# A change to a kernel

A Trainium2 kernel in raw Bass. Each change is traced through the code before it is run; then its result is given, and at the end why.

## The inputs

From the reference program:

~~~python
D_MODEL = 1024
BATCH = 1
SEQ = 256
DEPTH = 1
HEAD_DIM = 64
NSA_HEADS = 8
NSA_KV_HEADS = 2
NSA_GROUP = NSA_HEADS // NSA_KV_HEADS
SB_HEADS = 8
CMP_BLOCK = 32
CMP_STRIDE = 16
CMP_HIDDEN = HEAD_DIM
SEL_BLOCK = 64
SEL_TOPK = 16
WINDOW = 512
NSA_QBLOCK = 64
SB_QBLOCK = 128
N_BUCKETS = 32
MAX_DISTANCE = 128
D_FF = 4 * D_MODEL
EPS = 1e-6
FORCED_BONUS = 1e4
NEG_BLOCK = -1e9
NEG_LOGIT = -1e30
Q_A_W = NSA_HEADS * HEAD_DIM
KV_A_W = NSA_KV_HEADS * HEAD_DIM
GATE_A_W = NSA_HEADS * 3
SB_W = SB_HEADS * HEAD_DIM
IN_SPLITS = (Q_A_W, KV_A_W, KV_A_W, KV_A_W, KV_A_W, KV_A_W, KV_A_W, GATE_A_W, SB_W, SB_W, SB_W, D_MODEL, D_MODEL)
IN_WIDTH = Q_A_W + 6 * KV_A_W + GATE_A_W + 3 * SB_W + 2 * D_MODEL
MEM_LEN = 256
CHUNK = 128
SG_GROUPS = 8
SG_GROUP_DIM = 64
SG_WIDTH = SG_GROUPS * SG_GROUP_DIM
MLA_HEADS = 8
MLA_NOPE = 64
MLA_ROPE = 32
MLA_V = 64
MLA_QK = MLA_NOPE + MLA_ROPE
MLA_Q_RANK = 384
MLA_KV_RANK = 256
MLA_WIDTH = MLA_HEADS * MLA_V
MEM_HEADS = 4
COL_U = 0
def setup_inputs(seed=0):
    out = dict(first_inputs(seed))
    for name, value in second_inputs(seed + 1).items():
        if name != "x":
            out[name + "_2"] = value
    return out
def setup_inputs(seed=0):
    import zlib
    import numpy as np
    out = dict(_drawn_inputs(seed))
    spreads = {}
    factors = {'rel_bias': 3.27,
     'norm1_g': 8.0,
     'norm2_g': 5.325,
     'cmp_k_w1': 3.374,
     'cmp_k_w2': 3.211,
     'q_norm_g': 8.0,
     'k_norm_g': 8.0,
     'ffn1_norm_2': 2.901,
     'mix_norm_2': 2.846,
     'b_gate_2': 21.573,
     'sg_ln_g_2': 39.058,
     'sg_ln_b_2': 64.0,
     'mla_cq_norm_2': 8.0,
     'mla_ckv_norm_2': 8.0,
     'mla_q_norm_2': 8.0,
     'mla_k_norm_2': 8.0,
     'mem_norm_2': 8.0,
     'mem_q_norm_2': 8.0,
     'mem_k_norm_2': 8.0,
     'ffn2_norm_2': 10.623,
     'sg_b_2': 6.536}
    for name, (base, spread) in spreads.items():
        noise = np.random.default_rng([zlib.crc32(name.encode()), seed]).standard_normal(out[name].shape)
        drawn = base * np.exp(spread * noise) if base else spread * noise
        out[name] = __import__('jax').numpy.asarray(drawn.astype(out[name].dtype))
    for name, factor in factors.items():
        out[name] = (out[name] * factor).astype(out[name].dtype)
    return out
~~~

## The kernel

This version passes the check below. Parts that the changes do not touch are left out, as marked.

~~~python
from contextlib import ExitStack
import numpy as np
import concourse.bass as bass
from concourse import mybir
F32 = mybir.dt.float32
F32R = mybir.dt.float32r
I32 = mybir.dt.int32
ACT = mybir.ActivationFunctionType
ALU = mybir.AluOpType
AX = mybir.AxisListType
P = 128
T = 256
TT = T // P
D = 1024
KD = D // P
HD = 64
# ... lines 17 to 23 left out
CMP_STRIDE = 16
SLOT = 8
RAW_GATES = 4
MIX_BANKS = (3, 3, 4, 4, 5, 6)
# ... lines 28 to 34 stand in the diff
ADA_RING = 3
ADA_EARLY = 16
ADA_SB = (0, 2, 2, 2, 1, 2, 0, 0)
ADA_IN_KEYS, ADA_BEFORE_SB, ADA_IN_NSA, ADA_IN_UP, ADA_IN_MIX = 2, 5, (1, 3), (0, 2, 4), (0, 1, 2, 5, 6)
# ... lines 39 to 63 left out
def stream_chunks():
    out = []
    def stationary(name, cols, rows):
        for r in rows:
# ... lines 68 to 83 left out
    for b in range(4):
        stationary("w_in", span(b * HD, HD) + span((4 + b) * HD, HD), full)
# ... lines 86 to 91 left out
    for m in range(KD):
# ... lines 93 to 95 left out
        stationary("w_up_nsa", span(m * P), [span(b * HD, HD) + span((4 + b) * HD, HD) for b in range(4)])
# ... lines 97 to 124 left out
    for b in range(RAW_GATES):
        stationary("mla_w_ukv_2", span(2 * b * P, HD) + span((2 * b + 1) * P, HD), [span(0), span(P)])
        stationary("w_in_2", span(D_GATE + b * P), full)
    for k in range(2):
        for j in range(4):
            out.append(("mla_w_ukv_2", span(k * P), span(2 * j * P + HD, HD) + span((2 * j + 1) * P + HD, HD)))
# ... lines 131 to 161 left out
def shape_constants():
# ... lines 163 to 184 left out
    buckets = np.zeros((33, 512), np.float32)
    buckets[bucket, np.arange(512)] = dist >= 0
    buckets[32] = np.where(dist >= 0, 0, NEG)
# ... lines 188 to 198 left out
    sees = np.stack([i >= CMP_STRIDE * 2 - 1, i >= 0])
    return m, buckets, {"angle": angle, "phase": phase, "sees_a_block": sees, "eps": np.full((1, P), EPS)}
def plan_psum():
# ... lines 202 to 205 left out
    def turn(names, banks):
        for n, name in enumerate(names):
# ... lines 208 to 217 left out
    for m, b in enumerate(MIX_BANKS):
# ... lines 219 to 254 left out
def later_attn_names():
# ... lines 256 to 260 left out
    out += [f"ss_uq{h}" for h in range(8)]
    for b in range(RAW_GATES):
        out += [f"gate{b}", f"ss_uk{2 * b}", f"ss_uk{2 * b + 1}"]
    out += ["mla0"]
# ... lines 265 to 272 stand in the diff
def later_long_names():
    out = ["x1_ss", "x2_ss", "x3_ss"]
    out += [f"mlao{b}" for b in range(4)] + [f"memo{b}" for b in range(4)] + ["x4_ss"]
    return out
ROW_X, ROW_MEM, ROW_1, ROW_2, ROW_3, ROW_4 = range(6)
def build(nc, stream, ada, c_d, x_t, mem_t, cols_d, mats_d, buckets_d, table_d, pos_d, cmp_w2_d,
          cmp_pos_d, sg_w_d, sg_b_d, sg_ln_d, out_t):
    n_slots = stream.shape[0]
    where = plan_psum()
    with ExitStack() as ctx:
        def sb(name, shape, dt=F32):
            return ctx.enter_context(nc.sbuf_tensor(name, shape, dt))
        def sem(name):
            return ctx.enter_context(nc.semaphore(name))
        psum = [ctx.enter_context(nc.psum_tensor(f"bank{b}", [P, 512], F32)) for b in range(8)]
        rounded_view = {}
        def sb_split(name, shape):
            first = -(-nc.sbuf_base // 32) * 32
            t = sb(name, shape)
            rounded_view[t.name] = nc.alloc_sbuf_tensor_at(name + "_rounded", shape, F32R, offset=first)
            return t
        def R(ap):
            return bass.AP(rounded_view[ap.tensor.name], ap.offset, ap.ap)
# ... lines 296 to 302 left out
        ring = sb_split("ring", [P, RING * SLOT * P])
        rounded = sb_split("rounded", [P, HALVES * SLOT * P])
        ada_ring = sb("ada_ring", [P, ADA_RING, D])
        ada_acc = sb_split("ada_acc", [P, 2, D])
        mod = sb("mod", [P, 48])
        mats = sb_split("mats", [P, len(MATRICES), P])
        ident_rounded = sb("ident_rounded", [P, P], F32R)
        cols = sb("cols", [P, N_COLS])
        half_bias = sb("half_bias", [P, 24])
        x = sb("x", [P, KD, T])
        u_both = sb_split("u", [P, 2 * KD, T])
        u, u_lo = u_both[:, 0::2, :], u_both[:, 1::2, :]
        body = sb_split("body", [P, 64, T])
# ... lines 316 to 321 left out
        attn_a, attn_b = shared[:, 24:28, :], shared[:, 28:32, :]
# ... lines 323 to 326 left out
        attn_a_lo2, attn_c_lo2 = pair_q[:, 0:4, :], bias[:, 4:8, :]
        cmp_sb = attn_a[0:CMP_ROWS, 0, :].rearrange("p (w c) -> p w c", w=2)
        cmp_w2 = attn_a[:, 1, :].rearrange("p (w c) -> p w c", w=2)
# ... lines 330 to 332 left out
        squares = sb("squares", [P, SQ, T])
        log_ms = sb("log_ms", [P, T])
        rinv = sb("rinv", [P, 2, T])
        row_rinv = sb("row_rinv", [P, T])
        part = sb("part", [P, 2, T])
        mem_k = sb("mem_k", [P, 4, T])
        mem_v = sb("mem_v", [P, TT, 512])
        qa = sb("qa", [P, 4, T])
        kcat = sb_split("kcat", [P, 2, 528])
        attn_b_lo2 = flat(kcat[:, :, :])[:, 0:1024].rearrange("p (b t) -> p b t", t=T)
        vcat = sb("vcat", [P, TT, 2, 2, P])
        cmp_tanh = sb("cmp_tanh", [P, 2, 16])
        cmp_turned = sb("cmp_turned", [P, 2, 16])
# ... lines 346 to 353 stand in the diff
        gate_t = sb("gate_t", [P, 8, 6])
        sbw = flat(wide[:, 16:28, :]).rearrange("p (a b c) -> p a b c", a=2, b=4)
        logit = flat(wide[:, 24:32, :]).rearrange("p (a b) -> p a b", a=2)
        nsa_weights = [flat(wide[:, 28:32, :]), flat(wide[:, 16:20, :])]
# ... lines 358 to 362 left out
        sg_v = flat4(vcat[:, :, :, :, :])[:, 0:1024].rearrange("p (t c) -> p t c", t=TT)
        stats = sb("stats", [P, 2, 4, 6])
        turned = sb("turned", [P, 2, 2, 512])
# ... lines 366 to 370 left out
        pos_i = sb("pos_i", [P, T], I32)
        rope_n = row_squares[:, 0:4, :]
        rope = ada_ring[:, 0, :].rearrange("p (b t) -> p b t", t=T)
        sg_w = ada_ring[:, 1, :].rearrange("p (g t) -> p g t", t=P)
# ... lines 375 to 379 left out
        sg_stat = sb("sg_stat", [P, TT, 12])
        slot_full = [sem(f"slot_full{i}") for i in range(RING)]
        slot_used, slot_rounded, slot_split = sem("slot_used"), sem("slot_rounded"), sem("slot_split")
        slot_split_by_pool = sem("slot_split_by_pool")
        ada_full = [sem(f"ada_full{i}") for i in range(ADA_RING)]
        ada_early_full = [sem(f"ada_early_full{i}") for i in range(len(spare))]
        ada_summed = sem("ada_summed")
        bank_full = [sem(f"bank_full{b}") for b in range(8)]
        bank_free = [sem(f"bank_free{b}") for b in range(8)]
        loaded = {n: sem(f"loaded_{n}") for n in ("c", "x", "x_end", "mem", "mem_end", "mem_back", "cols", "mats", "bias_in", "small", "pos", "sg", "bias")}
        mem_stored, mem_summed = sem("mem_stored"), sem("mem_summed")
        bias_stored, bias_cmp_filled = sem("bias_stored"), sem("bias_cmp_filled")
        stored = sem("stored")
        c_tanh_ready = sem("c_tanh_ready")
        zeros_ready, lines_ready, sg_w_ready = sem("zeros_ready"), sem("lines_ready"), sem("sg_w_ready")
        squares_ready, k_squares_ready = sem("squares_ready"), sem("k_squares_ready")
        raw_rounded, raw_ready = sem("raw_rounded"), sem("raw_ready")
        row_squares_ready, row_rinv_ready = sem("row_squares_ready"), sem("row_rinv_ready")
        row_gathering, row_gathered = sem("row_gathering"), sem("row_gathered")
        rinv_ready, normed = sem("rinv_ready"), sem("normed")
        u_normed, u_rounded, u_ready = sem("u_normed"), sem("u_rounded"), sem("u_ready")
        mod_ready, half_bias_ready = sem("mod_ready"), sem("half_bias_ready")
        gate_t_ready, tanh_ready = sem("gate_t_ready"), sem("tanh_ready")
        cmp_tanh_ready, cmp_rinv_ready, cmp_k_ready = sem("cmp_tanh_ready"), sem("cmp_rinv_ready"), sem("cmp_k_ready")
        sb_log_ready, softplus_ready, sb_logits_ready = sem("sb_log_ready"), sem("softplus_ready"), sem("sb_logits_ready")
        logits_ready, weights_raw, weights_ready = sem("logits_ready"), sem("weights_raw"), sem("weights_ready")
        merged_raw, merged_rounded, merged_ready = sem("merged_raw"), sem("merged_rounded"), sem("merged_ready")
        silu_ready = sem("silu_ready")
        gate_scaled, half_copied = sem("gate_scaled"), sem("half_copied")
# ... lines 409 to 411 left out
            return KF - W1_WIDE + (0 if before == KF else 2 * KF2 - 2)
        mask_rounded = sem("mask_rounded")
        lines_cleared = sem("lines_cleared")
        hidden_raw, hidden_rounded, hidden_ready = sem("hidden_raw"), sem("hidden_rounded"), sem("hidden_ready")
# ... lines 416 to 422 stand in the diff
        act_step, dve_step = sem("act_step"), sem("dve_step")
        def full(eng, name):
            b, k = where[name]
            eng.wait_ge(bank_full[b], k + 1)
# ... lines 427 to 431 left out
        nth_split = {n: q for q, n in enumerate(split_slots)}
        first_of_pool = nth_split[next(i for i, c in enumerate(stream_chunks()) if c[0] == "w_in" and c[2] == span(C_MB)) // SLOT]
# ... lines 434 to 440 left out
        def ada_part(j):
            return slice(j * KD, (j + 1) * KD)
# ... lines 443 to 453 left out
        def bank(name):
            return psum[where[name][0]]
        def free(ins, name):
            ins.then_inc(bank_free[where[name][0]], 1)
        def mat(name):
            return mats[:, MAT[name], :]
        def col(name, i=0, rows=slice(0, P)):
            return cols[rows, AT[name] + i:AT[name] + i + 1]
# ... lines 462 to 468 left out
        def backwards(ap, last, n, by=1):
            (step, rows), *middle, (inner, _) = ap.ap
            return bass.AP(ap.tensor, ap.offset + last * inner, [[step, rows], *middle, [-by * inner, n]])
        LO, HI = slice(0, 64), slice(64, P)
# ... lines 473 to 476 left out
        def _(sp):
# ... lines 478 to 487 left out
            for half, name in ((slice(0, 4), "x"), (slice(4, 8), "x_end")):
                sp.dma_start(x[:, half, :], x_t[:, half, :]).then_inc(loaded[name], 16)
            sp.dma_start(c_row, c_d).then_inc(loaded["c"], 16)
            sp.dma_start(cols[:, :], cols_d).then_inc(loaded["cols"], 16)
            sp.dma_start(buckets, buckets_d).then_inc(loaded["bias_in"], 16)
            sp.dma_start(table[:, :], table_d).then_inc(loaded["bias_in"], 16)
# ... lines 494 to 497 left out
            for k in range(RING // 2, KD):
                load_ada_early(k)
                if k + 1 == KD:
                    sp.dma_start(mats[:, 1:, :], mats_d[:, 1:, :]).then_inc(loaded["mats"], 16)
                for n in (2 * k, 2 * k + 1):
                    load_again(n)
                if k == KD // 2:
                    for half, name in ((slice(0, 4), "mem"), (slice(4, 8), "mem_end")):
                        sp.dma_start(mem_n[:, half, :], mem_t[:, half, :]).then_inc(loaded[name], 16)
            for n in range(FIRST_SLOTS, 3 * RING):
                load_again(n)
            sp.dma_start(cmp_w2, cmp_w2_d).then_inc(loaded["small"], 16)
            for e, rr in enumerate((LO, HI)):
                sp.dma_start(kc_ext.rearrange("p w h t -> p (w h) t")[rr, :, T - e:T - e + 32],
                             cmp_pos_d[rr, :].unsqueeze(1).to_broadcast([HD, 4, 32])).then_inc(loaded["small"], 16)
            sp.dma_start(pos_i[:, :], pos_d).then_inc(loaded["pos"], 16)
# ... lines 514 to 526 left out
        def _(pe):
            at = {"chunk": 0, "owed": 0, "squares": 0}
            def mm(out, lhs, rhs, start=False, stop=False):
                return nc.tensor.matmul(out, lhs, rhs, start=start, stop=stop, skip_group_check=True)
            def claim(name):
                b, k = where[name]
                if k:
                    pe.wait_ge(bank_free[b], k)
                return psum[b]
            def done(ins, name):
                ins.then_inc(bank_full[where[name][0]], 1)
                slot_at[name] = max(at["chunk"] - 1, 0) // SLOT
# ... lines 539 to 675 left out
            pe.wait_ge(loaded["bias_in"], 32)
# ... lines 677 to 731 left out
            pe.wait_ge(loaded["mats"], 16)
# ... lines 733 to 736 left out
            pe.wait_ge(loaded["small"], 48)
# ... lines 738 to 881 left out
            pe.wait_ge(loaded["mem_back"], 32)
# ... lines 883 to 914 left out
            sum_squares("cq", "ones", 3)
            project("ckv1", KD, u_parts)
            project("kr", KD, u_parts)
            sum_squares("ckv", "ones", 2)
            project("qm0", KD, u_parts)
            project("qm1", KD, u_parts)
            sum_squares("qm0", "ones")
            project("qm2", KD, u_parts)
            sum_squares("qm1", "ones")
            project("qm3", KD, u_parts)
            sum_squares("qm2", "ones")
            evacuated(pe, "kr")
            done(mm(claim("kr_rot")[:, 0:T], mat("rotate"), kr[:, 0, :], True, True), "kr_rot")
            project_tokens(["sv0", "sv1"], KD, u_parts, 512, lambda: sum_squares("qm3", "ones"))
# ... lines 929 to 932 left out
            def sum_k_squares(b):
                for h in (2 * b, 2 * b + 1):
                    pe.wait_ge(k_squares_ready, h + 1)
                    done(mm(claim(f"ss_uk{h}")[:, 0:T], mat("ones"), k_squares[:, 2 * (h % 2) + b % 2, :], True, True),
# ... lines 937 to 947 left out
            def scores(i):
                if i < 8:
                    ps = claim(f"mla{i}")
                    mm(ps[:, 0:P], pair_q[:, i, 0:P], pair_k[:, i, 0:P], True)
                    done(mm(ps[:, P:384], pair_q[:, i, P:T], pair_k[:, i, :], stop=True), f"mla{i}")
                else:
# ... lines 954 to 956 left out
                    ps = claim(f"mem{h}")
                    mm(ps[:, 0:T], qa[:, h, 0:P], mem_k[:, h, :], True)
                    done(mm(ps[:, T:2 * T], qa[:, h, P:T], mem_k[:, h, :], stop=True), f"mem{h}")
            def turn(i):
                pe.wait_ge(weights_ready, 8 + i + 1)
                w = logit[:, 1 - i % 2, :]
                if i < 8:
                    ps = claim(f"mlat{i}")
                    for j in range(3):
                        ins = turn_block(ps, j * P, w[:, j * P:(j + 1) * P])
                    done(ins, f"mlat{i}")
                else:
                    ps = claim(f"memt{i - 8}")
# ... lines 970 to 973 left out
                    done(ins, f"memt{i - 8}")
# ... lines 975 to 978 left out
            def memory_values(h):
                w = turned[:, h % 2, 0, :]
                evacuated(pe, f"memt{h}")
                ps = claim(f"memo{h}")
                mm(ps[:, 0:T], mem_v[:, 0, h * P:(h + 1) * P], w[:, 0:T], True)
                done(mm(ps[:, 0:T], mem_v[:, 1, h * P:(h + 1) * P], w[:, T:2 * T], stop=True), f"memo{h}")
            for n in ("uv0", "uv1", "mem_v0", "mem_v1"):
                evacuated(pe, n)
            pe.wait_ge(normed, 16)
# ... lines 988 to 998 stand in the diff
                    project(f"gate{2 * i + RAW_GATES + 1}", KD, u_parts)
                elif i == 10:
                    pe.wait_ge(sg_ready, 4)
                    for m in range(KD):
                        project(f"br_a{m}", 4, (attn_a, attn_a_lo2))
# ... lines 1004 to 1009 left out
                        if m == 7:
                            memory_values(3)
                        project(f"br_b{m}", 4, (attn_b, attn_b_lo2), (lambda i: evacuated(pe, f"mlao{i}")) if m == 0 else None)
                if i < 11:
# ... lines 1014 to 1027 stand in the diff
            def mix_step(m, k):
                chunk = at["chunk"]
                w_hi, w_lo = take()
                give_back(mm(mix_out(m), w_hi, R(merged[:, k, :]), k == 0 and m not in (1, 3)), chunk)
                mm(mix_out(m), w_hi, R(merged_lo2[:, k, :]))
                return mm(mix_out(m), w_lo, R(merged[:, k, :]), stop=k == KD - 1)
            for m in (0, 2, 4, 5):
                claim(f"mix2_{m}")
# ... lines 1036 to 1053 left out
        def _(pool):
# ... lines 1055 to 1061 left out
            def split_slot(q):
                pool.wait_ge(slot_rounded, q + 1)
                w = slot_weights(split_slots[q])
                pool.tensor_tensor(R(w), w, R(slot_round(q)), ALU.subtract).then_inc(slot_split_by_pool, 1)
            evacuated(pool, "bias")
            pool.memset(vcmp, 0.0).then_inc(zeros_ready, 1)
            pool.dma_start(bias_rows, bias_line).then_inc(bias_stored, 16)
# ... lines 1069 to 1071 left out
            pool.dma_start(bias, bass.AP(bias_rows.tensor, bias_rows.offset, [[1, P], [512, 8], [1, T]])
                           ).then_inc(loaded["bias"], 16)
# ... lines 1074 to 1079 left out
            pool.wait_ge(loaded["bias"], 16)
            for t, seen in enumerate((P // CMP_STRIDE - 1, N_CMP)):
# ... lines 1082 to 1107 left out
            pool.dma_start(R(mem_hi), mem_parts_kept[0]).then_inc(loaded["mem_back"], 16)
# ... lines 1109 to 1111 left out
            pool.dma_start(R(mem_lo), mem_parts_kept[1]).then_inc(loaded["mem_back"], 16)
            load_ada(ADA_UP, ADA_MIX)
            gather_squares(ROW_1, "mix", lambda i: load_ada(ADA_MIX + i - 1, ADA_MIX + i))
            split_slots_until("mem_v1")
            load_ada(ADA_MIX + gathered_blocks(ROW_1) - 1, 48 - ADA_EARLY)
            pool.wait_ge(ada_summed, 48)
            pool.dma_start(sg_w[:, :, :], sg_w_d).then_inc(loaded["sg"], 16)
# ... lines 1119 to 1126 stand in the diff
                gather_squares(row, last)
            split_slots_until("f2d7")
        @block.scalar
        def _(act):
# ... lines 1131 to 1133 left out
            def round_slot(q, n):
# ... lines 1135 to 1137 left out
                a(R(slot_round(q)), slot_weights(n), ACT.Copy).then_inc(slot_rounded, 1)
# ... lines 1139 to 1172 left out
            def round_row(row, hi, lo):
                for i in range(KD):
                    act.wait_ge(u_normed, (row - (row > ROW_2)) * KD + i + 1)
                    a(R(hi[:, i, :]), lo[:, i, :], ACT.Copy).then_inc(u_rounded, 1)
# ... lines 1177 to 1183 left out
            def copy(dst, name, src=None, reach=HALVES, **kw):
                output(name, reach)
                free(a(dst, bank(name)[:, 0:T] if src is None else src, ACT.Copy, **kw), name)
            def spread_heads(dst, name):
                output(name)
                src = bank(name)[:, :].rearrange("p (b s d) -> p b s d", s=2, d=HD)
                dst = dst.rearrange("p (b s) c -> p b s c", s=2)
                a(dst[:, :, 0, 0:HD], src[:, :, 0, :], ACT.Copy)
                free(a(dst[:, :, 1, HD:P], src[:, :, 1, :], ACT.Copy), name)
            nc.scalar.preload_act_table_set("exp_and_others")
            act.wait_ge(loaded["x"], 16)
            row_square(merged, x, lambda i: act.wait_ge(loaded["x_end"], 16) if i == KD // 2 else None)
            act.wait_ge(loaded["c"], 16)
            a(c_tanh, c_row, ACT.Tanh, scale=0.5).then_inc(c_tanh_ready, 1)
            nc.scalar.preload_act_table_set("natural_log_exp_and_others")
            act.wait_ge(loaded["cols"], 16)
            row_inv("x_ss", 0)
            full(act, "bias")
            free(a(bias_line, bank("bias")[0:8, :], ACT.Copy, scale=HD ** 0.5), "bias")
            for k in range(KD):
# ... lines 1204 to 1207 left out
                if k >= KD // 2:
                    for i in (2 * k - KD, 2 * k + 1 - KD):
                        act.wait_ge(loaded["mem" if i < KD // 2 else "mem_end"], 16)
                        a(mem_squares[:, i, :], mem_n[:, i, :], ACT.Square).then_inc(row_squares_ready, 1)
            act.wait_ge(zeros_ready, 3)
            for t in range(TT):
                output(f"vsw{t}")
            for t in range(TT):
                src = bank(f"vsw{t}")[:, t * T:(t + 1) * T].rearrange("p (r s d) -> p r s d", r=2, d=HD)
                a(vcat[:, t, :, 0, 0:HD], src[:, :, 0, :], ACT.Copy)
                free(a(vcat[:, t, :, 1, HD:P], src[:, :, 1, :], ACT.Copy), f"vsw{t}")
            for t in range(TT):
                spread_heads(pair_v[:, t, :, :], f"vsb{t}")
            for w, n in enumerate(("kc", "vc")):
                output(n)
                for h, own in enumerate((LO, HI)):
                    for e, rr in enumerate((LO, HI)):
                        ins = a(kc_ext[rr, w, h, 0:T - e], bank(n)[own, w * T + e:(w + 1) * T], ACT.Copy)
                free(ins, n)
            def key_blocks(first):
                for b in (first, first + 1):
                    output(f"kb{b}")
                    ps = bank(f"kb{b}")[:, b % 2 * T:(b % 2 + 1) * T]
                    a(pair_k[LO, 2 * b, :], ps[LO, :], ACT.Copy)
                    free(a(pair_k[HI, 2 * b + 1, :], ps[HI, :], ACT.Copy), f"kb{b}")
# ... lines 1233 to 1238 left out
            inv_rms("ks", HD, None)
            for b in range(4):
                square(f"qa{b}")
                inv_rms(f"qa{b - 1}" if b else "kw", HD, (lambda: taken((None, "ks", "kw", "qa0")[b])) if b else None)
                if b == 0:
# ... lines 1244 to 1249 stand in the diff
                     bank(f"cmp_hid_{n}")[0:CMP_ROWS, 0:HD].unsqueeze(1).to_broadcast([CMP_ROWS, 2, HD]))
                if n == "k":
                    inv_rms("qa3", HD, lambda: taken("qa1"))
            def sb_log(h):
# ... lines 1254 to 1271 left out
            def nsa_exp(i):
                w = nsa_weights[i % 2]
                at = [w[:, 0:128], w[:, 128:256], w[:, 256:512], w[:, 512:768], w[:, 768:768 + N_CMP], w[:, 784:784 + N_CMP]]
                exps(i, {k: (s, s) for k, s in enumerate(at)})
            act.wait_ge(mem_stored, 32)
            sb_log(0)
            for h in range(8):
# ... lines 1279 to 1281 left out
                if h == 0:
                    nc.scalar.preload_act_table_set("exp_and_others")
                    for w, n in enumerate("kv"):
                        output(f"cmp_turn_{n}", HALVES - 1)
                        for s, rr in enumerate((LO, HI)):
                            ins = a(cmp_tanh[rr, w, 0:N_CMP], bank(f"cmp_turn_{n}")[rr, s * N_CMP:(s + 1) * N_CMP], ACT.Tanh, scale=0.5)
                        ins.then_inc(cmp_tanh_ready, 1)
                    output("ga_turn", HALVES - 1)
                    free(a(gate_tanh[:, :, :], bank("ga_turn")[:, 0:48].rearrange("p (t g) -> p t g", t=TT), ACT.Tanh, scale=0.5), "ga_turn")
                    nc.scalar.preload_act_table_set("natural_log_exp_and_others")
                if h == 1:
                    output("cmp_out_k")
                    a(cmp_k[:, 0, 0:N_CMP], bank("cmp_out_k")[:, 0:N_CMP], ACT.Copy)
# ... lines 1295 to 1298 left out
                    a(vcmp[0:N_CMP, 0, 0:HD], ps[0:N_CMP, 0:HD], ACT.Copy)
                    free(a(vcmp[0:N_CMP, 1, HD:P], ps[0:N_CMP, HD:P], ACT.Copy), "cmp_out_v")
                if h == 2:
                    output("ss_cmp")
                    free(a(cmp_k[:, 2, 0:N_CMP], bank("ss_cmp")[:, 0:N_CMP], ACT.Ln, scale=1.0 / HD, bias=col("eps")), "ss_cmp")
# ... lines 1304 to 1310 left out
            for i in range(8):
# ... lines 1312 to 1315 left out
                for br, c in enumerate("sw"):
                    output(f"nsat{i}{c}")
                    ps = bank(f"nsat{i}{c}")
                    a(turned[:, i % 2, br, 0:384], ps[:, 0:384], ACT.Copy)
                    free(a(turned_c[0:N_CMP, i % 2, br, :], ps[0:N_CMP, 384:512], ACT.Copy), f"nsat{i}{c}")
# ... lines 1321 to 1323 left out
            def round_merged(before, lo, first=None, then=None):
                for m in range(KD):
# ... lines 1326 to 1330 left out
                    a(R(merged[:, m, :]), lo[:, m, :], ACT.Copy).then_inc(merged_rounded, 1)
# ... lines 1332 to 1335 left out
            def round_hidden(i):
                a(R(hidden[:, i, :]), hidden_lo[:, i, :], ACT.Copy).then_inc(hidden_rounded, 1)
            def memory_key_square(m):
                if m % 2 == 0:
                    square(f"mem_k{m // 2}")
            def memory_key_inv(m):
                b = m // 2
                if m % 2:
                    inv_rms(f"mem_k{b}", P, lambda: taken(f"mem_k{b - 2}" if b >= 2 else f"qa{b + 2}"))
            nc.scalar.preload_act_table_set("natural_log_exp_and_others")
            round_merged(0, merged_lo1, memory_key_inv, memory_key_square)
            row_square(row_squares, x, lambda i: taken(f"mix{i}"))
            row_inv("x1_ss")
            shift_row(ROW_1, 3)
            for t in range(TT):
                copy(mem_v[:, t, :], f"mem_v{t}", bank(f"mem_v{t}")[:, :])
            nc.scalar.preload_act_table_set("silu_and_others")
            def copy_half(dst, name):
                output(name)
                a(dst, bank(name)[:, T:2 * T], ACT.Copy).then_inc(half_copied, 1)
# ... lines 1356 to 1368 left out
            def round_and_square(row, last, i, gain, after):
# ... lines 1370 to 1372 left out
                a(R(u[:, i, :]), x[:, i, :], ACT.Copy, scale=col(gain, i)).then_inc(u_rounded, 1)
# ... lines 1374 to 1403 left out
            def round_raw(i):
                taken(f"f1d{i}")
                a(R(raw[:, i, :]), x[:, i, :], ACT.Copy, scale=col("mix_norm_2", i)).then_inc(raw_rounded, 1)
# ... lines 1407 to 1415 left out
            def latent_block(i, name, gain, k):
                square(name)
                free(a(latent[:, i, :], bank(name)[:, 0:T], ACT.Copy, scale=col(gain, k)), name)
# ... lines 1419 to 1427 left out
            for s in range(2):
                a(k_squares[HI, s, :], ps[HI, 0:T], ACT.Square, scale=0.5 ** 0.5)
                a(k_squares[LO, 2 + s, :], ps[LO, 0:T], ACT.Square, scale=0.5 ** 0.5)
            free(a(kr[:, 0, :], ps[:, 0:T], ACT.Copy, scale=col("mla_k_rope")), "kr")
# ... lines 1432 to 1440 left out
            for t in range(TT):
                copy(sg_v[:, t, :], f"sv{t}", bank(f"sv{t}")[:, :])
# ... lines 1443 to 1446 left out
            def k_square(b):
                output(f"uk{b}")
                ps = bank(f"uk{b}")
                a(k_squares[LO, b % 2, :], ps[LO, 0:T], ACT.Square).then_inc(k_squares_ready, 1)
                a(k_squares[HI, 2 + b % 2, :], ps[HI, 0:T], ACT.Square).then_inc(k_squares_ready, 1)
# ... lines 1452 to 1464 left out
            a(sg_v[:, :, :], sg_v[:, :, :], ACT.Gelu).then_inc(gelu_ready, 1)
# ... lines 1466 to 1515 left out
        def _(dve):
# ... lines 1517 to 1519 left out
            def split_slot(q, n):
# ... lines 1521 to 1524 left out
                v.tensor_tensor(R(w), w, R(slot_round(q)), ALU.subtract).then_inc(slot_split, 1)
# ... lines 1526 to 1581 left out
            v.memset(mat("ones"), 1.0).then_inc(ones_ready, 1)
            dve.wait_ge(loaded["cols"], 16)
            v.tensor_scalar(half_bias[:, :], cols[:, AT["b_gate_2"]:AT["b_gate_2"] + 24], 0.5, None, ALU.mult).then_inc(half_bias_ready, 1)
            dve.wait_ge(loaded["c"], 16)
# ... lines 1586 to 1598 left out
            def low_part_of_u(i):
                dve.wait_ge(u_rounded, ROW_X * KD + i + 1)
                v.scalar_tensor_tensor(out=R(u_lo[:, i, :]), in0=u_lo[:, i, :], scalar=mod[:, i:i + 1], in1=R(u[:, i, :]),
                                       op0=ALU.add, op1=ALU.subtract).then_inc(u_ready, 1)
# ... lines 1603 to 1683 left out
            def nsa_logits(i):
# ... lines 1685 to 1692 left out
                own, all_keys = backwards(bias[:, h, :], P - 1, P), backwards(bias[:, h, :], T - 1, T)
# ... lines 1694 to 1717 left out
            dve.wait_ge(loaded["bias"], 16)
# ... lines 1719 to 1722 left out
            dve.wait_ge(gate_t_ready, TT)
# ... lines 1724 to 1736 left out
            def rest_of_merged(n, m, lo):
                dve.wait_ge(merged_rounded, n + 1)
                v.tensor_tensor(R(lo[:, m, :]), lo[:, m, :], R(merged[:, m, :]), ALU.subtract).then_inc(merged_ready, 1)
            def rest_of_hidden(n, i):
                dve.wait_ge(hidden_rounded, n + 1)
                v.tensor_tensor(R(hidden_lo[:, i, :]), hidden_lo[:, i, :], R(hidden[:, i, :]), ALU.subtract).then_inc(hidden_ready, 1)
# ... lines 1743 to 1777 left out
            def rope_steps():
                dve.wait_ge(loaded["pos"], 16)
# ... lines 1780 to 1820 left out
            def add_both(name, m, gate):
                full(dve, name)
                halves = bank(name)[:, :].rearrange("p (h t) -> p h t", h=2)
# ... lines 1824 to 1826 left out
            def add_and_split(last, gate, gain, row, reach_later=False):
                def low_part(i):
                    dve.wait_ge(u_rounded, row * KD + i + 1)
                    v.scalar_tensor_tensor(out=R(u_lo[:, i, :]), in0=x[:, i, :], scalar=gain[:, i:i + 1], in1=R(u[:, i, :]),
                                           op0=ALU.mult, op1=ALU.subtract).then_inc(u_ready, 1)
# ... lines 1832 to 1845 left out
            def raw_low_part(i):
                dve.wait_ge(raw_rounded, i + 1)
                v.scalar_tensor_tensor(out=R(raw_lo[:, i, :]), in0=x[:, i, :], scalar=gains("mix_norm_2")[:, i:i + 1],
                                       in1=R(raw[:, i, :]), op0=ALU.mult, op1=ALU.subtract).then_inc(raw_ready, 1)
# ... lines 1850 to 1888 left out
            for first, n, last, sums, meanwhile in ((0, 3, "cq2", "ss_cq", "ckv1"), (3, 2, "ckv1", "ss_ckv", "qm0")):
# ... lines 1890 to 1892 left out
                for i in range(first, first + n):
# ... lines 1894 to 1902 left out
                    v.tensor_tensor(R(lo), lo, R(z), ALU.subtract).then_inc(latent_ready, 1)
# ... lines 1904 to 1930 left out
            for h in range(8):
                name, (own, pe_rows) = f"uk{h // 2}", ((LO, HI), (HI, LO))[h % 2]
                ahead(f"ss_uk{h}")
                r = take_rinv()
                ins = v.scalar_tensor_tensor(out=pair_k[own, h, :], in0=bank(name)[own, 0:T], scalar=col("mla_k_nope", 0, own),
                                             in1=r[own, :], op0=ALU.mult, op1=ALU.mult)
# ... lines 1937 to 1941 left out
            for t in range(TT):
                step(v.bn_stats(sg_stat[:, t, 0:6], sg_v[:, t, :]))
                ins = v.bn_aggr(sg_stat[:, t, 6:8], sg_stat[:, t, 0:6])
            ins.then_inc(sg_var_ready, 1)
            def sg_norm():
                ahead("su3")
                dve.wait_ge(sg_dev_ready, 1)
                dve.wait_ge(loaded["sg"], 48)
                for t in range(TT):
                    s = sg_v[:, t, :]
                    step(v.tensor_scalar(s, s, sg_stat[:, t, 6:7], sg_stat[:, t, 9:10], ALU.subtract, ALU.mult))
                    step(v.tensor_tensor(s, s, sg_ln[:, 0, :], ALU.mult))
                    v.tensor_tensor(s, s, sg_ln[:, 1, :], ALU.add).then_inc(sg_ln_ready, 1)
            def logits(i):
# ... lines 1956 to 1958 left out
                if i < 8:
# ... lines 1960 to 1963 left out
                    v.scalar_tensor_tensor(out=w[:, 0:P], in0=ps[:, 0:P], scalar=scale, in1=mat("not_after"), op0=ALU.mult, op1=ALU.add)
                    v.tensor_scalar(w[:, P:T], ps[:, P:T], scale, None, ALU.mult)
                    free(v.scalar_tensor_tensor(out=w[:, T:384], in0=ps[:, T:384], scalar=scale, in1=mat("not_after"),
                                                op0=ALU.mult, op1=ALU.add), name)
                    taken(name)
                    v.tensor_reduce(out=st[:, 0, 0:1], in_=w[:, 0:P], axis=AX.X, op=ALU.max, negate=True)
                    v.tensor_reduce(out=st[:, 0, 1:2], in_=w[:, P:384], axis=AX.X, op=ALU.max, negate=True).then_inc(logits_ready, 1)
                else:
                    name = f"mem{i - 8}"
                    output(name)
                    step(v.tensor_reduce(out=st[:, 0, 2:4], in_=bank(name)[:, :].rearrange("p (t k) -> p t k", t=2),
                                         axis=AX.X, op=ALU.max, negate=True))
# ... lines 1976 to 1993 left out
                free(v.scalar_tensor_tensor(out=dst, in0=gates[:, g, :], scalar=1.0, in1=bank(name)[:, 0:T],
                                            op0=ALU.add, op1=ALU.mult), name)
            def spatial_output(b, c):
                if c == 0:
# ... lines 1998 to 2007 stand in the diff
                    v.tensor_tensor(R(attn_a_lo2[:, b, :]), attn_a_lo2[:, b, :], R(attn_a[:, b, :]), ALU.subtract).then_inc(sg_ready, 1)
            def add_branch(m):
                taken(f"br_b{m}")
                v.tensor_tensor(merged_lo2[:, m, :], merged_lo2[:, m, :], part[:, m % 2, :], ALU.add).then_inc(branches_added, 1)
            for i in range(12):
# ... lines 2013 to 2035 left out
                for n in SPATIAL_AT.get(i, ()):
                    spatial_output(*divmod(n, TT))
# ... lines 2038 to 2050 left out
def lay_out(a):
    a = {k: np.asarray(v) for k, v in a.items()}
    sq = {k: (v[0] if k not in ("x", "c", "rel_bias", "mem_2", "positions_2") else v) for k, v in a.items()}
# ... lines 2054 to 2058 left out
    src = dict(sq)
    for n in ("cmp_k_w1", "cmp_v_w1"):
        pairs = sq[n].reshape(2 * CMP_CHUNKS, P, HD)
        src[n] = np.concatenate([pairs[0::2], pairs[1::2]], axis=2)
# ... lines 2063 to 2065 left out
    for i, (name, rows, cols) in enumerate(chunks):
        w = src[name]
        stream[i // SLOT, :, i % SLOT, :] = w[rows] if cols is None else w[np.ix_(rows, cols)]
    ada = sq["ada_w"].T.reshape(6, KD, P, D)
    ada = np.concatenate([ada[1::-1].transpose(1, 0, 2, 3).reshape(16, P, D), ada[2:].reshape(32, P, D)])
    mats, buckets, consts = shape_constants()
    q, k = sq["mla_q_norm_2"], sq["mla_k_norm_2"]
    pe = np.concatenate([q[64:96], q[80:96], q[64:80]])
    twice = lambda v: np.concatenate([v, v])
    vec = {n: sq[n] for n in ("norm1_g", "norm2_g", "ffn1_norm_2", "mix_norm_2", "ffn2_norm_2", "mem_norm_2", "ada_b",
                              "b_gate_2", "mla_cq_norm_2", "mla_ckv_norm_2", "mem_q_norm_2", "mem_k_norm_2")}
    vec["q_norm"] = twice(sq["q_norm_g"])
    for i, n in enumerate(("k_cmp_norm", "k_slc_norm", "k_win_norm")):
        vec[n] = twice(sq["k_norm_g"][i])
# ... lines 2080 to 2084 left out
    cols = np.concatenate([np.asarray(vec[n], np.float32).reshape(c, P) for n, c in VECTORS]).T
    def feature_major(v):
        return np.ascontiguousarray(v.reshape(T, KD, P).transpose(2, 1, 0))
    table = np.concatenate([a["rel_bias"], np.ones((1, 8), np.float32)])
    pos_rows = sq["cmp_pos"].T
    out = {
        "stream": stream.reshape(n_slots, P, SLOT * P), "ada": ada, "c": np.broadcast_to(a["c"].reshape(1, D), (P, D)), "x_t": feature_major(a["x"]),
        "mem_t": feature_major(a["mem_2"]), "cols": cols, "mats": mats.transpose(1, 0, 2), "buckets": buckets,
# ... lines 2093 to 2099 stand in the diff
def kernel(**inputs):
    import concourse.bacc as bacc
    from concourse.bass_utils import run_bass_kernel_spmd
    arrays = lay_out(inputs)
# ... lines 2104 to 2109 left out
    return np.ascontiguousarray(got.transpose(2, 1, 0)).reshape(1, T, D)
~~~

## The check

Each version is built for the chip and then run in the instruction-level simulator with its race detector on. The run must end, and the outputs must be finite and agree with the reference within bounds. A version can fail by a data race, a semaphore race, a deadlock, NaN or inf, wrong values, a read of memory that it has not written, or a refusal by the build. The simulator fills memory that was never written with NaN and refuses most reads of bytes that still belong to an earlier tile. The race detector takes semaphore waits and drains, with what follows from them, as order. Queue order serves between TensorE's matmuls and transposes, except in the row-tile case below; on another engine it does not order a compute instruction's write after an earlier compute instruction's read, whatever the distance. It also counts as data races, when nothing orders them, two engines on one PSUM bank and 32-partition quadrant, reads included; two matmuls from different row tiles of one tiling mode into one bank and quadrant; and two Pool instructions in which different Q7 cores both read or both write the same 16 partitions, the cores being counted from each operand's start partition. A wait on an engine's compute instruction covers its earlier compute instructions. Most reads of SBUF or PSUM bytes last written under another tensor's name are refused, padding included.

## Change 1, to the kernel above

~~~diff
--- before.py
+++ after.py
@@ -28,7 +28,7 @@
 W1_WIDE = 9
 MIX_EARLY = len(MIX_BANKS)
 C_BEFORE = ((0, 1, 2), (3, 4), (5, 6), (7,))
-SPATIAL_AT = {2: (0,), 3: (1,), 4: (2,), 5: (3,), 6: (4,), 7: (5,), 8: (6, 7)}
+SPATIAL_AT = {2: (0, 1), 4: (2, 3), 6: (4, 5), 8: (6, 7)}
 SQ = 3
 RING = 6
 HALVES = 4
@@ -265,8 +265,8 @@
     for i in range(12):
         if i < 11:
             out += [f"mla{i + 1}" if i < 7 else f"mem{i - 7}"]
+        out += ["sg{}{}".format(*divmod(n, TT)) for n in SPATIAL_AT.get(i, ())]
         out += [f"mlat{i}" if i < 8 else f"memt{i - 8}"]
-        out += ["sg{}{}".format(*divmod(n, TT)) for n in SPATIAL_AT.get(i, ())]
     return out
 def long_names():
     return ["mem_ss", "qa1"] + [f"sbo{b}" for b in range(3)]
@@ -346,8 +346,9 @@
         cmp_k = sb("cmp_k", [P, 4, 16])
         pair_v = sb("pair_v", [P, TT, 8, P])
         bias_cmp = sb("bias_cmp", [P, 8, TT, N_CMP])
-        lines = sb("lines", [P, 1024])
-        buckets, bias_line, sg_b = lines[0:33, 0:512], lines[0:8, 512:1024], lines[0:1, :]
+        lines = sb_split("lines", [P, 1024])
+        buckets, bias_line = lines[0:33, 0:512], lines[0:8, 512:1024]
+        sg_b, sg_b_hi = lines[:, 0:512], lines[:, 512:1024]
         vcmp = lines[:, 0:256].rearrange("p (s c) -> p s c", s=2)
         table = sb("table", [33, 8])
         gate_tanh = sb("gate_tanh", [P, TT, 24])
@@ -416,7 +417,7 @@
         latent_ready, k_pe_ready = sem("latent_ready"), sem("k_pe_ready")
         rope_angle_ready, rope_ready = sem("rope_angle_ready"), sem("rope_ready")
         sg_var_ready, sg_dev_ready, sg_ln_ready = sem("sg_var_ready"), sem("sg_dev_ready"), sem("sg_ln_ready")
-        sg_ready = sem("sg_ready")
+        sg_ready, sg_b_ready, halves_rounded = sem("sg_ready"), sem("sg_b_ready"), sem("halves_rounded")
         branches_added = sem("branches_added")
         gelu_ready, raw_gate_ready = sem("gelu_ready"), sem("raw_gate_ready")
         ones_ready = sem("ones_ready")
@@ -988,11 +989,15 @@
             scores(0)
             for b in range(2, 4):
                 project(f"su{b}", KD, u_parts)
-            def spatial(b, c):
-                name = f"sg{b}{c}"
-                ps = claim(name)
-                mm(ps[:, 0:T], sg_v[:, c, b * P:(b + 1) * P], sg_w[:, 2 * b:2 * b + 2, :], True)
-                done(mm(ps[:, 0:T], mat("ones"), lines[:, b * T:(b + 1) * T], stop=True), name)
+            def spatial(blocks):
+                for b, c in blocks:
+                    ps = claim(f"sg{b}{c}")
+                    for s, own in enumerate((LO, HI)):
+                        mm(ps[own, 0:P], sg_v[:, c, b * P + s * HD:b * P + (s + 1) * HD], sg_w[:, 2 * b + s, :], True)
+            def spatial_bias(blocks):
+                for b, c in blocks:
+                    name = f"sg{b}{c}"
+                    done(mm(bank(name)[:, 0:P], R(mat("halves")), R(sg_b[:, b * P:(b + 1) * P]), stop=True), name)
             for i in range(12):
                 if i < 10:
                     project(f"gate{2 * i + RAW_GATES}", KD, u_parts)
@@ -1014,14 +1019,17 @@
                     scores(i + 1)
                     if i and i % 2 == 0 and i <= 8:
                         latent_values(i // 2 - 1)
+                    if i == 2:
+                        pe.wait_ge(sg_ln_ready, TT)
+                        pe.wait_ge(sg_w_ready, 1)
+                        pe.wait_ge(sg_b_ready, 5)
+                        pe.wait_ge(halves_rounded, 1)
+                    blocks = [divmod(n, TT) for n in SPATIAL_AT.get(i, ())]
+                    spatial(blocks)
                     if i > 8:
                         memory_values(i - 9)
                     turn(i)
-                if i == 2:
-                    pe.wait_ge(sg_ln_ready, TT)
-                    pe.wait_ge(sg_w_ready, 1)
-                for n in SPATIAL_AT.get(i, ()):
-                    spatial(*divmod(n, TT))
+                    spatial_bias(blocks)
             def mix_out(m):
                 first = T if m in (1, 3) else 0
                 return bank(f"mix2_{m}")[:, first:first + T]
@@ -1119,8 +1127,14 @@
             pool.dma_start(sg_ln[:, :, :], sg_ln_d).then_inc(loaded["sg"], 16)
             pool.memset(lines[:, :], 0.0).then_inc(lines_cleared, 1)
             pool.wait_ge(lines_cleared, 1)
-            pool.dma_start(sg_b, sg_b_d).then_inc(loaded["sg"], 16)
+            pool.dma_start(sg_b[0::32, :], sg_b_d).then_inc(loaded["sg"], 16)
             pool.wait_ge(loaded["sg"], 48)
+            pool.tensor_copy(R(sg_b_hi), sg_b).then_inc(sg_b_ready, 1)
+            for rows in (slice(0, 32), slice(64, 96)):
+                pool.tensor_copy(R(sg_b[rows, :]), sg_b[rows, :]).then_inc(sg_b_ready, 1)
+            pool.wait_ge(sg_b_ready, 1)
+            for rows in (slice(32, 64), slice(96, P)):
+                pool.tensor_tensor(R(sg_b[rows, :]), sg_b[rows, :], R(sg_b_hi[rows, :]), ALU.subtract).then_inc(sg_b_ready, 1)
             pool.affine_select(out=sg_w[:, :, :], in_=sg_w[:, :, :], compare_op=ALU.is_ge, fill=0.0, base=0,
                                pattern=[[0, 8], [1, P]], channel_multiplier=-1).then_inc(sg_w_ready, 1)
             for row, last in ((ROW_2, "w2_"), (ROW_3, "f1d"), (ROW_4, "mix2_")):
@@ -1244,6 +1258,7 @@
                     round_row(ROW_MEM, mem_n, mem_n_lo)
             act.wait_ge(loaded["mats"], 16)
             a(ident_rounded[:, :], mat("ident"), ACT.Copy).then_inc(mask_rounded, 1)
+            a(R(mat("halves")), mat("halves"), ACT.Copy).then_inc(halves_rounded, 1)
             a(R(mat("not_before")), mat("not_before"), ACT.Copy).then_inc(mask_rounded, 1)
             for w, n in enumerate("kv"):
                 copy(cmp_sb[:, w, :].rearrange("p (r c) -> p r c", r=2), f"cmp_hid_{n}",
@@ -1998,10 +2013,8 @@
                     taken(f"su{b}")
                 name = f"sg{b}{c}"
                 output(name)
-                for s, rr in enumerate((LO, HI)):
-                    ins = v.tensor_tensor(attn_a_lo2[rr, b, c * P:(c + 1) * P], attn_a[rr, b, c * P:(c + 1) * P],
-                                          bank(name)[rr, s * P:(s + 1) * P], ALU.mult)
-                free(ins, name)
+                free(v.tensor_tensor(attn_a_lo2[:, b, c * P:(c + 1) * P], attn_a[:, b, c * P:(c + 1) * P], bank(name)[:, 0:P], ALU.mult),
+                     name)
                 if c == TT - 1:
                     taken(name)
                     step(v.tensor_copy(R(attn_a[:, b, :]), attn_a_lo2[:, b, :]))
@@ -2093,7 +2106,7 @@
         "table": table, "pos": np.broadcast_to(a["positions_2"], (P, T)),
         "cmp_w2": np.stack([block_diagonal(sq["cmp_k_w2"]), block_diagonal(sq["cmp_v_w2"])], 1),
         "cmp_pos": np.concatenate([pos_rows, pos_rows]),
-        "sg_w": sq["sg_w_2"].transpose(2, 0, 1), "sg_b": sq["sg_b_2"].reshape(1, 8 * P),
+        "sg_w": sq["sg_w_2"].transpose(2, 0, 1), "sg_b": np.repeat(np.stack([sq["sg_b_2"][0::2], sq["sg_b_2"][1::2]]).reshape(2, 4 * P), 2, axis=0),
         "sg_ln": np.broadcast_to(np.stack([sq["sg_ln_g_2"], sq["sg_ln_b_2"]])[None], (P, 2, 512)),
     }
     return {n: np.ascontiguousarray(v) for n, v in out.items()}
~~~

### Trace

1. The hunks, in the diff's order.
 - `SPATIAL_AT`: trips 2, 4, 6, 8 each take two blocks (8 in total, as before).
 - `later_attn_names`: the `sg` names move before `mlat`/`memt`, which changes bank turns.
 - `lines` becomes a split tensor; `sg_b` is columns 0:512 and `sg_b_hi` columns 512:1024, both on 128 rows.
 - New semaphores `sg_b_ready` and `halves_rounded`.
 - PE: `spatial` writes 64-partition halves of a bank, columns 0:128; `spatial_bias` closes the group after `turn(i)`.
 - PE waits move into the `i < 11` branch, before `spatial`.
 - Pool: a four-row DMA, then one copy to `sg_b_hi`, two in-place copies and two subtractions.
 - ACT: in-place rounding of `mat("halves")`.
 - DVE: one 128-row multiply replaces two 64-row ones.
 - Host: `sg_b` becomes [4, 512].

2. Names and claims. At trip 2 the plan lists `mla3`, `sg00`, `sg01`, `mlat2`. PE claims `mla3` in `scores(3)`, then `sg00` and `sg01` in `spatial`, then `mlat2` in `turn(2)`. At trip 8 it is `mem1`, `sg30`, `sg31`, `memt0`, and PE claims in that order. Trip 10 has no blocks, and the `sg_ready` wait at 4 follows trip 8. The turn over banks (lines 208 to 217) is left out, so the distance between reuses cannot be formed. The printed order agrees.

3. PSUM accumulation. For `sg00`, the first matmul writes partitions 0..63 and the second 64..127, each with start. Does the second clear the bits of the first? The Trainium skill's PSUM page puts the zero region at one bank times the quadrants written, so quadrants 2 and 3 are cleared and 0 and 1 are kept. The bias matmul has start False and covers columns 0:128 on all four quadrants, whose bits are set by then. It adds. All contractions use 128 rows, so there is one row tile. `turn(2)` in between writes another claimed name.

4. Values. `sg_b_2` after the depth index is [8, 128]. The stack gives even groups, then odd groups, as 512 columns; the repeat gives rows even, even, odd, odd. `sg_b[0::32]` is rows 0, 32, 64, 96. With `halves` as ones inside each 64-row block (its definition is left out), output partitions 0..63 receive rows 0 and 32, and 64..127 receive rows 64 and 96. Row 0 ends as the rounded value and row 32 as the remainder, so their sum is the bias. Block b reads columns b*128 on, which is group 2b for the low half and 2b+1 for the high half. This matches `sg_w[:, 2*b+s, :]` and the 64-column slices of `sg_v`.

5. DVE. The output and both inputs use 128 partitions: columns c*128 of `attn_a` and bank columns 0:128. One input is in PSUM, which is legal. `output(name)` precedes it and `free` follows it. This closes.

6. Who writes the bytes that `spatial_bias` reads? `R(sg_b)` is read on all rows. Rows 0:32 and 64:96 are written under the rounded name by the copies, 32:64 and 96:128 by the subtractions. The memset writes zero into the remaining rows first, so none is unwritten. The four instructions after the first copy raise `sg_b_ready` to 5, the value PE awaits. The names agree. Pool touches only SBUF.

7. Pool order in that block. The lines are:
 `pool.tensor_copy(R(sg_b_hi), sg_b).then_inc(sg_b_ready, 1)`
 `pool.tensor_copy(R(sg_b[rows, :]), sg_b[rows, :])`, with rows 0:32 and then 64:96.
 The first reads `sg_b` on 128 rows, columns 0:512. The second writes `sg_b` rows 0:32, columns 0:512, in place. Is there a wait between them? `pool.wait_ge(sg_b_ready, 1)` stands only after both in-place copies. It orders the subtractions on 32:64 and 96:128 behind the first copy, but not the copies on 0:32 and 64:96. Equal partitions mean the same Q7 cores (0, 1 and 4, 5) do both. The check nevertheless says that queue order off TensorE does not order a write after an earlier read, at any distance. The second copy's write of 0:32 and the third's of 64:96 therefore conflict with the first's read. The GPSIMD page of the Trainium skill says that completion gates whatever waits on the semaphore and does not hold back the next Pool instruction. No other wait lies between. This is an unordered write after read on every schedule.

8. For comparison, the DVE block rewrites `attn_a` in place only after `taken(name)`, although DVE itself read it. That is the guard missing from step 7.

9. ACT and `halves`. `a(R(mat("halves")), mat("halves"), ACT.Copy)` follows the loop in which `square("qa3")` has been issued, while `inv_rms("qa3", ...)` comes later. If the PE sum for `qa3` uses `mat("halves")`, as a per-head sum over 64 rows suggests, PE may read it while ACT rewrites it. The only new wait on this rounding, `pe.wait_ge(halves_rounded, 1)`, stands far later, at trip 2. Such a sum, or `ss_cmp`, read under the plain name after the rounded write would also be refused. The PE lines that name the matrix (within 733 to 881) are left out, so this stays a probable second fault. `ident` has a separate rounded tensor, which avoids that question for it.

10. The removed and moved waits. `sg_ln_ready` and `sg_w_ready` are still awaited before the first spatial matmul. `sg_w_ready` is raised by `affine_select` after the bias work, and Pool waits there only on its own semaphore. No cycle shows in the printed lines.

11. Weighing. The riskiest PE and value changes hold in the printed lines. The fault of step 7 is certain from those lines: an in-place Pool write over bytes that the previous Pool copy reads, with the wait placed two instructions late. The `halves` rewrite probably adds an earlier unordered pair, or a refused read if the name check meets it first. The forecast is a data race.

Verdict before the run: it fails with a data race (chance of passing: 6 in 100).

### Result

The version read memory that it had not written, or went out of bounds.

~~~text
RuntimeError: Attempt to read data for sbuf tensor mats (id: 14) accessed memory that's potentially conflicting with
  - mats_rounded_52 (line 292, 
~~~

## Trying a fix

Step 9 found it: a plain read of `mats` (id 14) met bytes under `mats_rounded_52` from line 292, probably `halves`; the message is cut and names no reader. Rounded `halves` needs separate bytes; dead `sg_b_hi` costs no space. Step 7's pair and the Q7 overlaps need Pool waits.

~~~diff
--- before.py
+++ after.py
@@ -998,5 +998,5 @@
                 for b, c in blocks:
                     name = f"sg{b}{c}"
-                    done(mm(bank(name)[:, 0:P], R(mat("halves")), R(sg_b[:, b * P:(b + 1) * P]), stop=True), name)
+                    done(mm(bank(name)[:, 0:P], R(sg_b_hi[:, 0:P]), R(sg_b[:, b * P:(b + 1) * P]), stop=True), name)
             for i in range(12):
                 if i < 10:
@@ -1131,9 +1131,12 @@
             pool.wait_ge(loaded["sg"], 48)
             pool.tensor_copy(R(sg_b_hi), sg_b).then_inc(sg_b_ready, 1)
+            pool.wait_ge(sg_b_ready, 1)
             for rows in (slice(0, 32), slice(64, 96)):
                 pool.tensor_copy(R(sg_b[rows, :]), sg_b[rows, :]).then_inc(sg_b_ready, 1)
-            pool.wait_ge(sg_b_ready, 1)
             for rows in (slice(32, 64), slice(96, P)):
                 pool.tensor_tensor(R(sg_b[rows, :]), sg_b[rows, :], R(sg_b_hi[rows, :]), ALU.subtract).then_inc(sg_b_ready, 1)
+            pool.wait_ge(sg_b_ready, 5)
+            pool.wait_ge(loaded["mats"], 16)
+            pool.tensor_copy(R(sg_b_hi[:, 0:P]), mat("halves")).then_inc(halves_rounded, 1)
             pool.affine_select(out=sg_w[:, :, :], in_=sg_w[:, :, :], compare_op=ALU.is_ge, fill=0.0, base=0,
                                pattern=[[0, 8], [1, P]], channel_multiplier=-1).then_inc(sg_w_ready, 1)
@@ -1259,5 +1262,4 @@
             act.wait_ge(loaded["mats"], 16)
             a(ident_rounded[:, :], mat("ident"), ACT.Copy).then_inc(mask_rounded, 1)
-            a(R(mat("halves")), mat("halves"), ACT.Copy).then_inc(halves_rounded, 1)
             a(R(mat("not_before")), mat("not_before"), ACT.Copy).then_inc(mask_rounded, 1)
             for w, n in enumerate("kv"):
~~~

`mat("halves")` keeps its plain name throughout, and PE reads a rounded copy that `halves_rounded` announces. The wait at 1 orders the in-place copies after the first read; the wait at 5 orders reuse of `sg_b_hi` and `affine_select` after row-offset instructions on other Q7 cores. No SBUF is added. The left-out bank turns could still hide a deadlock or a count mismatch, since the plan now lists `sg` before `mlat` while `done` for `sg` still follows `mlat`. Chance of passing: 77 in 100.

The patched version passed the check.

The run confirms that no refusal or race remains in the patched version, which was not run on a chip. The matrix was `halves`: its in-place rounding is the only write under the rounded name of `mats` that the patch takes away. The run does not show which reader the message meant; it is likely a left-out TensorE line. "needs separate bytes" overstates: rounding in place after the last plain read would also keep the names in order. No run tested the Pool waits alone. The wait at 5 before `affine_select` is needed, because the copies and subtractions that start at a later row put other Q7 cores on partitions that `affine_select` also uses. No further place to mend shows in the printed lines.

## Why change 1 failed

The rule is the check's: most reads of bytes last written under another tensor's name are refused. Before the change `halves` was not rounded in place in the printed lines, so its plain reads, likely per-head sums, met plain writes. On a chip both names are the same bytes. If the entries are 0 and 1, as `scale=1.0 / HD` suggests, rounding leaves them unchanged and only the checker objects (not run).

The trace in hindsight. Step 9 reached the cause, including the refused plain read and `ss_cmp`, but held it "a probable second fault". Step 11 allowed that the `halves` fault comes earlier, yet called only step 7 certain and forecast a data race without working out from the lines which fault is met first. The ACT line stands just after the `ident_rounded` copy, before the compressed attention; the Pool block stands after `pool.wait_ge(ada_summed, 48)`, far later. HD-scaled sums still to come made the refusal the likely earlier event.

Step 7's unordered pair agrees with the stated check, but no run shows it reported. The patched version does not have it: `pool.wait_ge(sg_b_ready, 1)` now precedes the in-place copies.

Step 7 also says "Equal partitions mean the same Q7 cores (0, 1 and 4, 5) do both". Cores are counted from the operand's start partition, so the copy on rows 64:96 runs on cores 0 and 1, while the 128-row copy reads those rows on cores 4 and 5. By the same count the row-offset instructions overlap `affine_select` on other cores, which the trace did not see; the wait for 5 orders them.

To carry over. When a change writes existing bytes through a second tensor name, list the reads under the first name that come after it with no write under the first name between, and place that refusal in time against any other fault before ranking them.
